# A change to a kernel

A Trainium2 kernel in Tile. Each change is traced through the code before it is run; then its result is given, and at the end why.

## The inputs

From the reference program:

~~~python
D_MODEL = 1024
BATCH = 1
SEQ = 256
DEPTH = 1
MEM_LEN = 256
POOL_WIDTH = D_MODEL // 2
POOL_WINDOWS = (2, 4, 8, 16)
POOL_GROUP = POOL_WIDTH // len(POOL_WINDOWS)
ATTN_WIDTH = D_MODEL - POOL_WIDTH
ATTN_HEAD_DIM = 64
ATTN_HEADS = ATTN_WIDTH // ATTN_HEAD_DIM
IN_WIDTH = POOL_WIDTH + 3 * ATTN_WIDTH
MOBA_BLOCK = 256
MOBA_TOPK = 3
Q_CHUNK = 16
XATTN_HEADS = 4
XATTN_HEAD_DIM = D_MODEL // XATTN_HEADS
D_FF = -(-8 * D_MODEL // (3 * 256)) * 256
DEEPNORM_ALPHA = (2.0 * DEPTH) ** 0.25
DEEPNORM_BETA = (8.0 * DEPTH) ** -0.25
LN_EPS = 1e-5
kernel_name = "hymba_pool_moba_deepnorm_layer"
_drawn_inputs = setup_inputs
def setup_inputs(seed: int = 0) -> dict:
    key = jax.random.key(seed)
    ks = jax.random.split(key, 20)
    f32 = jnp.float32
    nrm = lambda k, shape, s: jax.random.normal(k, shape, f32) * s
    L, D = DEPTH, D_MODEL
    return {
        "x": nrm(ks[0], (BATCH, SEQ, D), 1.0),
        "mem": nrm(ks[1], (BATCH, MEM_LEN, D), 1.0),
        "w_in": nrm(ks[2], (L, D, IN_WIDTH), D ** -0.5),
        "w_pool": nrm(ks[3], (L, len(POOL_WINDOWS), POOL_GROUP, POOL_GROUP), POOL_GROUP ** -0.5),
        "pool_scale": 1.0 + nrm(ks[4], (L, POOL_WIDTH), 0.02),
        "w_out": nrm(ks[5], (L, D, D), D ** -0.5 * DEEPNORM_BETA),
        "ln1_g": 1.0 + nrm(ks[6], (L, D), 0.02),
        "ln1_b": nrm(ks[7], (L, D), 0.02),
        "w_xq": nrm(ks[8], (L, D, D), D ** -0.5),
        "w_xkv": nrm(ks[9], (L, D, 2 * D), D ** -0.5),
        "w_xo": nrm(ks[10], (L, D, D), D ** -0.5 * DEEPNORM_BETA),
        "ln2_g": 1.0 + nrm(ks[11], (L, D), 0.02),
        "ln2_b": nrm(ks[12], (L, D), 0.02),
        "w_gate": nrm(ks[13], (L, D, D_FF), D ** -0.5),
        "w_up": nrm(ks[14], (L, D, D_FF), D ** -0.5),
        "w_down": nrm(ks[15], (L, D_FF, D), D_FF ** -0.5 * DEEPNORM_BETA),
        "ln3_g": 1.0 + nrm(ks[16], (L, D), 0.02),
        "ln3_b": nrm(ks[17], (L, D), 0.02),
    }
def setup_inputs(seed=0):
    import zlib
    import numpy as np
    out = dict(_drawn_inputs(seed))
    spreads = {}
    factors = {'pool_scale': 8.0,
     'ln1_b': 2.761,
     'ln2_g': 2.728,
     'ln2_b': 2.769,
     'ln3_g': 2.861,
     'ln3_b': 2.874}
    for name, (base, spread) in spreads.items():
        noise = np.random.default_rng([zlib.crc32(name.encode()), seed]).standard_normal(out[name].shape)
        drawn = base * np.exp(spread * noise) if base else spread * noise
        out[name] = __import__('jax').numpy.asarray(drawn.astype(out[name].dtype))
    for name, factor in factors.items():
        out[name] = (out[name] * factor).astype(out[name].dtype)
    return out
~~~

## The kernel

This version passes the check below. Parts that the changes do not touch are left out, as marked.

~~~python
# ... lines 1 to 4 stand in the diff
from concourse.masks import make_identity
from concourse._compat import with_exitstack
F32 = mybir.dt.float32
F32R = mybir.dt.float32r
AF = mybir.ActivationFunctionType
OP = mybir.AluOpType
AX = mybir.AxisListType
P = 128
D = 1024
S = 256
T = S // P
KD = D // P
CW = 256
# ... lines 18 to 21 left out
NFC = DFF // CW
WINDOWS = (2, 4, 8, 16)
PADW = 16
ALPHA = 2.0 ** 0.25
EPS = 1e-5
NEG = -3.0e38
RAW_BUFS, W_BUFS, LATE_BUFS = 7, 8, 1
A8_BUFS = 11
# ... lines 30 to 35 stand in the diff
LAST = DOWN[-2:]
ALL = slice(None)
CUT = 640
def r32(t):
    return t.bitcast(F32)
class Stream:
    def __init__(self, nc, raw_pool, pool):
        self.nc, self.raw_pool, self.pool = nc, raw_pool, pool
        self.fourth, self.held_raw = {}, {}
        self.src, self.raws, self.tiles, self.homes = [], [], [], []
        self.loads, self.splits = {}, {}
        self.used, self.held = 0, True
        self.pace, self.asked = 1, 0
        self.cuts, self.casts = {}, {}
        self.late, self.ahead = None, W_BUFS
    def add(self, src, parts=2):
        n = src.shape[1] // parts
        first = len(self.src)
        self.src += [src[:, i * n:(i + 1) * n, :] for i in range(parts)]
        return range(first, len(self.src))
    def add_fourth(self, src, of):
        number = len(self.src)
        self.src.append(src)
        self.fourth[number] = of
        self.held_raw[of] = number
        return number
    def before(self, number, load):
        self.loads.setdefault(number, []).append(load)
# ... lines 64 to 74 left out
                raw = self.raw_pool.tile(self.shape(i), F32, tag="raw", name=f"w{i}r")
# ... lines 76 to 86 left out
        self.late, self.ahead = (len(self.tiles), pool), W_BUFS + LATE_BUFS + 1
    def fetch_ahead(self):
        while len(self.raws) < len(self.src):
            i, done = len(self.raws), len(self.tiles)
            waiting = [j for j in range(len(self.homes), i)
# ... lines 92 to 95 left out
    def prepare(self, upto, eng=None):
        nc = self.nc
        while len(self.tiles) < min(upto, len(self.src)):
            i = len(self.tiles)
            src = self.src[i]
            for split in self.splits.pop(i, []):
                split()
            self.fetch(i + 1, nc.sync)
            raw = self.raws[i]
            shape = self.shape(i)
            pool = self.pool
            tags = [{"tag": "hi"}, {"tag": "lo"}]
            if self.late and (i - self.late[0]) % self.ahead < LATE_BUFS:
                pool = self.late[1]
            elif self.late and (i - self.late[0]) % self.ahead == LATE_BUFS:
                pool, tags = self.spare, [{"tag": "pair", "bufs": 3}] * 2
            hi = pool.tile(shape, F32R, name=f"w{i}h", **tags[0])
            lo = pool.tile(shape, F32R, name=f"w{i}l", **tags[1])
            for group in self.casts.get(i, [[slice(None)]]):
                for s in group:
                    nc.scalar.copy(hi[:, :, s], raw[:, :, s])
                if i + 1 in self.fourth:
                    self.fetch(i + 2, nc.sync)
                    nxt = self.raws[i + 1]
                    nc.vector.tensor_add(nxt[:, 0], self.raws[self.fourth[i + 1]][:, 0], nxt[:, 1])
                s = slice(group[0].start, group[-1].stop)
                (eng or nc.vector).tensor_sub(lo[:, :, s], raw[:, :, s], r32(hi[:, :, s]))
            self.tiles.append((hi, lo))
            self.fetch_ahead()
# ... lines 125 to 127 left out
    def get(self, numbers, k):
        n = self.src[numbers[0]].shape[1]
        self.prepare(numbers[k // n] + 1)
        self.asked += 1
        if not self.held and self.asked % self.pace == 0:
            self.prepare(min(self.used + self.ahead, len(self.tiles) + 1))
        return self.parts_of(numbers, k)
    def parts_of(self, numbers, k):
        n = self.src[numbers[0]].shape[1]
        hi, lo = self.tiles[numbers[k // n]]
        return hi[:, k % n, :], lo[:, k % n, :]
    def rows(self, numbers):
        return sum(self.src[i].shape[1] for i in numbers)
    def done(self, numbers, k):
        n = self.src[numbers[0]].shape[1]
        if k % n == n - 1:
            self.used += 1
# ... lines 145 to 151 stand in the diff
    dram = ctx.enter_context(tc.tile_pool(name="dram", bufs=1, space=bass.MemoryType.DRAM))
    rp = ctx.enter_context(tc.tile_pool(name="raw", bufs=RAW_BUFS, side="right"))
    wp = ctx.enter_context(tc.tile_pool(name="weights", bufs=W_BUFS))
    ap = ctx.enter_context(tc.tile_pool(name="acts", bufs=A8_BUFS))
    sp = ctx.enter_context(tc.tile_pool(name="small", bufs=3))
    pa = ctx.enter_context(tc.tile_pool(name="pacc", bufs=4, space=bass.MemoryType.PSUM))
    pb = ctx.enter_context(tc.tile_pool(name="pmisc", bufs=4, space=bass.MemoryType.PSUM))
    ctx.enter_context(tc.manual_schedule())
    early = ctx.enter_context(ExitStack())
    ep = early.enter_context(tc.tile_pool(name="early", bufs=1))
    def a8(name, dt=F32):
        return ap.tile([P, KD, S], dt, tag="a8", name=name)
    def bank(name):
        return pb.tile([P, 512], F32, tag="b", name=name)
    def accbank(name):
        return pa.tile([P, 512], F32, tag="acc", name=name)
    ws = Stream(nc, rp, wp)
    ws.spare = sp
    def cols(w, c):
        return ws.add(w[c])
    def rows(w, k0, c0, nk=1, width=D):
        return ws.add(w[k0 * P:(k0 + nk) * P, c0:c0 + width].rearrange("(k p) n -> p k n", p=P), 1)
# ... lines 174 to 183 left out
    c_v = [ws.add(block(w_qkv, (KD + i) * P * 1024, (2, 512)), 1) for i in range(KD // 2)]
    ws.cuts[0] = [(slice(0, 256), nc.scalar), (slice(256, 512), nc.scalar)]
    ws.casts[0] = [[slice(0, 128), slice(128, 256)], [slice(256, 512)]]
    c_u = [cols(w_u, c) for c in range(2)]
    c_xk = [cols(w_xk, c) for c in range(4)]
    mix_z = dram.tile([P, 2, len(MIXED), 512], F32, name="mix_z")
    mix_w = dram.tile([P, len(MIXED), 512], F32, name="mix_w")
    c_mix = [{}, {}]
    for j in range(len(MIXED)):
        c_mix[j]["y"] = ws.add(w_mix[:, 0:2, j, :], 1)[0]
        c_mix[j]["z"] = ws.add(mix_z[:, :, j, :], 1)[0]
    c_mix[0]["o"] = ws.add(w_mix[:, 3, :, :], 1)[0]
    for j in range(len(MIXED)):
        c_mix[j]["w"] = ws.add_fourth(mix_w[:, j:j + 1, :], c_mix[j]["y"])
# ... lines 198 to 204 stand in the diff
    c_dn = {}
    for j, c in enumerate(SUMMED):
        add = {"y": lambda: ws.add(w_sum[:, 0:2, j, :], 1)[0],
               "o": lambda: ws.add(w_sum[:, 3, j:min(j + 2, len(SUMMED)), :], 1)[0],
               "w": lambda: ws.add_fourth(sum_w[:, j:j + 1, :], c_dn[c]["y"]),
               "z": lambda: ws.add(sum_z[:, :, j, :], 1)[0]}
        c_dn[c] = {}
        for what in "ozyw" if c == SUMMED[-1] else "yowz" if j % 2 == 0 else "ywz":
            c_dn[c][what] = add[what]()
    for c in LAST:
        c_dn[c] = [ws.add(w_down[k * P:(k + 1) * P, :].rearrange("(k p) n -> p k n", p=P), 1)[0]
                   for k in (2 * c, 2 * c + 1)]
    xt = ap.tile([P, T, D], F32, tag="a8", name="xt")
    class Both:
        def __init__(self, name):
            self.tiles = [ap.tile([P, KD // 2, 2, S], F32R, tag="a8", name=f"{name}{i}") for i in range(2)]
        def parts(self, k, n, ts=ALL):
            t, j = self.tiles[k // 4], k % 4
            return t[:, j:j + n, 0, ts], t[:, j:j + n, 1, ts]
        def pair(self, k, ts=ALL):
            t, j = self.tiles[k // 4], k % 4
            return t[:, j, 0, ts], t[:, j, 1, ts]
        def both(self, k):
# ... lines 228 to 234 stand in the diff
    ws.homes += [home[1][:, 0:1, :], home[1][:, 1:2, :], home[1][:, 2:4, :]]
    def load_xt(k, n=2):
        nc.sync.dma_start(xr[:, k:k + n, :], block(x_t, k * P * S, (n, S)))
# ... lines 238 to 246 stand in the diff
    psc = pool_w[:, 4 * P:]
    def load_pool():
        nc.sync.dma_start(pool_w, w_pool)
    gb, gbs = {}, {}
    def load_norm(tag, i, v):
        def load():
            if i not in gbs:
                gbs[i] = ap.tile([P, 2, D], F32, tag="a8", name=f"gb{i}")
# ... lines 255 to 261 stand in the diff
        nc.sync.dma_start(mix_z, w_mix[:, 1:3])
        nc.sync.dma_start(mix_w, w_mix[:, 1])
    def load_first():
        gbs[1] = ap.tile([P, 2, D], F32, tag="a8", name="gb1")
# ... lines 266 to 274 stand in the diff
    def begin_sums(i):
        js = slice(i * THIRD, (i + 1) * THIRD)
        nc.sync.dma_start(sum_z[:, :, js], w_sum[:, 1:3, js])
    def begin_second(i):
        js = slice(i * THIRD, (i + 1) * THIRD)
        nc.sync.dma_start(sum_w[:, js], w_sum[:, 1, js])
    for i, c in enumerate((1, 2, 8)):
        ws.before(c_gu[c][0], lambda i=i: begin_sums(i))
        ws.before(c_gu[c][2], lambda i=i: begin_second(i))
    def add_to(dst, src):
        nc.gpsimd.dma_start(dst, src, accum_op=OP.add, max_dma_last_dim=8192)
    def add_quarters(i):
        js = slice(i * THIRD, (i + 1) * THIRD)
        add_to(sum_z[:, :, js], w_sum[:, 2:4, js])
        add_to(sum_w[:, js], sum_z[:, 1, js])
    ident = cp.tile([P, P], F32, name="ident")
# ... lines 291 to 307 left out
    def three(ps, w, y, start, stop, part=False):
        (wa, wb), (ya, yb) = w, y
        nc.tensor.matmul(ps, wa, ya, start=start, stop=False, skip_group_check=part)
        nc.tensor.matmul(ps, wa, yb, start=False, stop=False, skip_group_check=part)
        nc.tensor.matmul(ps, wb, ya, start=False, stop=stop, skip_group_check=part)
    def pair(hl, *ix):
        return hl[0][ix], hl[1][ix]
    def proj_both(pss, numbers, yT, group=KD):
        for k0 in range(0, KD, group):
            for k in range(k0, k0 + group):
                hi, _ = ws.get(numbers, k)
# ... lines 319 to 322 left out
            for k in range(k0, k0 + group):
                _, lo = ws.parts_of(numbers, k)
# ... lines 325 to 331 left out
    def proj_n(pss, numbers, yT, last=True):
# ... lines 333 to 338 left out
    def proj_rows(acc, chunks, get, pieces, first, last, free, again=False):
        last_k = sum(ws.rows(numbers) for numbers in chunks) - 1
        k0 = 0
        for numbers in chunks:
            nk = ws.rows(numbers)
            for t in sorted({piece[0] for piece in pieces}):
                for j in range(nk):
                    k = k0 + j
                    y = pair(get(k), ALL, slice(t * P, (t + 1) * P))
                    hi, lo = ws.get(numbers, j)
                    for piece in pieces:
                        if piece[0] == t:
                            s = slice(*piece[1:])
                            three(acc[piece], y, (hi[:, s], lo[:, s]), first and k == 0, last and k == last_k,
                                  again)
                    if free and t == pieces[-1][0]:
                        ws.done(numbers, j)
                    yield
            k0 += nk
    def run(gen, n=None):
        while n is None or n > 0:
            if next(gen, gen) is gen:
                return False
            n = None if n is None else n - 1
        return True
    def split(h, l, ps):
        nc.scalar.copy(h, ps)
        nc.vector.tensor_sub(l, ps, r32(h))
    def split_scaled(h, l, ps, scale):
        nc.scalar.mul(h, ps, scale)
        nc.vector.scalar_tensor_tensor(l, ps, scale, r32(h), op0=OP.mult, op1=OP.subtract)
    def transpose_tok(dst, tok, t, k0):
        ps = bank("tp")
        for k in range(4):
# ... lines 373 to 378 stand in the diff
        ps = bank("busy")
        spark = nc.const_aps.tensor(0.0, [P, P], F32)
        for _ in range(n):
            nc.tensor.matmul(ps[:, :P], spark, spark, start=True, stop=True)
    qk = [(accbank if i < 4 else bank)(f"pqk{i}") for i in range(8)]
    def keep_qk(i):
        dst, ps = qkT[:, i, :], qk[i]
        if i < 4:
            nc.scalar.mul(dst, ps[:, S:], HD ** -0.5)
            nc.vector.scalar_tensor_tensor(dst, ps[:, :S], HD ** -0.5, dst, op0=OP.mult, op1=OP.add)
        else:
            nc.scalar.copy(dst, ps[:, S:])
            nc.vector.tensor_add(dst, ps[:, :S], dst)
    def product_qk(k):
        x_hi, x_lo = xT.pair(k)
        first, last = k == 0, k == KD - 1
# ... lines 395 to 431 left out
        ws.before_split(c_qk[k][0], lambda k=k: split_xt(k))
# ... lines 433 to 449 left out
    ws.held = False
    for k in range(KD):
        ws.held = k >= 6
        product_qk(k)
    ws.held = False
    def exps(dst, src, mx, sign=1.0):
        sm = sp.tile([P, 2], F32, name="sm", bufs=6)
        for j in range(2):
            nc.scalar.activation(dst[:, j, :], src[:, j, :], AF.Exp, bias=mx[:, j:j + 1], scale=sign,
                                 accum_out=sm[:, j:j + 1])
        return sm
    def scaled(dst, sm):
        nc.vector.reciprocal(sm, sm)
        for j in range(2):
            nc.vector.tensor_scalar(dst[:, j, :], dst[:, j, :], sm[:, j:j + 1], None, op0=OP.mult)
    def negmax(src):
        mx = sp.tile([P, 2], F32, name="mx", bufs=6)
        nc.vector.tensor_reduce(mx, src, op=OP.max, axis=AX.X, negate=True)
        return mx
    probs = {}
    def scores(hq, t):
# ... lines 471 to 479 left out
        for j in range(2):
            pr = sp.tile([P, 2, S], F32, name="pr", bufs=PR_BUFS)[:, :, :w]
# ... lines 482 to 487 left out
        for pr, sm in todo:
            scaled(pr, sm)
    cT = ap.tile([P, 2, 4, S], F32R, tag="a8", name="cT")
    forms = ap.tile([P, len(MIXED), 8, P], F32, tag="a8", name="forms")
    pts, mixed = {}, {}
# ... lines 493 to 497 left out
    def add_forms(q, eng=nc.vector):
        eng.tensor_sub(q[..., 4:6, :], q[..., 0:2, :], q[..., 1:4:2, :])
        eng.tensor_sub(q[..., 6, :], q[..., 5, :], q[..., 0, :])
        eng.tensor_add(q[..., 7, :], q[..., 2, :], q[..., 6, :])
    def mix_forms(i):
        t = ap.tile([P, 2, 8, P], F32R, tag="a8", name=f"mix{i}")
        mixed[i] = t[:, 0], t[:, 1]
# ... lines 505 to 519 left out
    def attend(hp):
        s0, s1 = pts[hp]
        po = bank("po")
# ... lines 523 to 527 left out
        hi, lo = home_of(4 + hp)
# ... lines 529 to 545 left out
    def mix_pool(g):
        pm = bank("pm")
        nc.tensor.matmul(pm[:, :S], pool_w[:, g * P:(g + 1) * P], upad[:, g, PADW:], start=True, stop=True)
        hi, lo = home_of(g)
# ... lines 550 to 553 left out
    def do_v():
        pieces = [(t, 0, 512) for t in range(T)]
        acc = {piece: accbank("pv") for piece in pieces}
        yield from proj_rows(acc, c_v, xT.pair, pieces, True, True, True)
        for piece in pieces:
# ... lines 559 to 572 left out
        for f, ps in enumerate(pss):
            nc.scalar.copy(hi[:, f], ps[:, :S])
        for f, ps in enumerate(pss):
            nc.vector.tensor_sub(left[:, f], ps[:, :S], r32(hi[:, f]))
        for f, ps in enumerate(pss):
            nc.vector.tensor_add(lo[:, f], ps[:, S:], left[:, f])
    def do_xk():
        for c in range(4):
            pss = [accbank("pxk") for _ in range(2)]
            yield from proj_both(pss, c_xk[c], mT, KD if c else 4)
            left = sp.tile([P, 2, S], F32, name="xkl", tag="pr", bufs=PR_BUFS)
            split_both(*[y[:, 2 * c:2 * c + 2, :] for y in xkT], left, pss)
    v, u, xk = do_v(), do_u(), do_xk()
    ws.pace = 3
# ... lines 587 to 607 left out
    ws.held = True
# ... lines 609 to 611 left out
    ws.held = False
# ... lines 613 to 619 left out
    ws.pace = 2
# ... lines 621 to 626 left out
    for i in range(len(MIXED)):
        mix_forms(i)
    run(xk)
    ws.pace = 1
    early.close()
    late = ctx.enter_context(tc.tile_pool(name="late", bufs=LATE_BUFS))
    rows_of = {}
# ... lines 634 to 640 stand in the diff
            self.st = sp.tile([P, 4, 6], F32, name="st")
            self.n = 0
        def add(self, c0, c1, acc):
            self.sum(c0, c1, acc)
            self.measure(c0, c1)
        def sum(self, c0, c1, acc):
            s = slice(c0, c1)
            nc.vector.scalar_tensor_tensor(self.r[:, s], self.tok[:, s], ALPHA, acc, op0=OP.mult, op1=OP.add)
        def measure(self, c0, c1, src=None):
            nc.vector.bn_stats(self.st[:, self.n, :], self.r[:, c0:c1] if src is None else src)
            if self.n == 0:
                squares = self.st[:, 0, 2:3]
                nc.vector.tensor_scalar(squares, squares, EPS * D, None, op0=OP.add)
            self.n += 1
        def stats(self):
            self.mv = sp.tile([P, 2], F32, name="mv")
            nc.vector.bn_aggr(self.mv, self.st[:, :self.n, :])
            self.rs = sp.tile([P, 1], F32, name="rs")
            nc.gpsimd.tensor_tensor(self.rs, self.mv[:, 1:2], mhalf, op=OP.pow)
        def centre(self, c0, c1, src=None):
            s = slice(c0, c1)
            r = self.r[:, s]
            nc.vector.scalar_tensor_tensor(r, r if src is None else src, self.mv[:, 0:1], gb["g", self.i][:, s],
                                           op0=OP.subtract, op1=OP.mult)
        def scale(self, c0, c1):
            s = slice(c0, c1)
            nc.vector.scalar_tensor_tensor(self.dst[:, s], self.r[:, s], self.rs, gb["b", self.i][:, s],
                                           op0=OP.mult, op1=OP.add)
        def scale_rows(self, c0, c1):
            s = slice(c0, c1)
            nc.scalar.activation(self.dst[:, s], self.r[:, s], AF.Copy, bias=0.0, scale=self.rs)
# ... lines 672 to 677 stand in the diff
                self.centre(*half)
            for half in HALVES:
# ... lines 680 to 701 stand in the diff
                return got
    h1 = ap.tile([P, T, D], F32, tag="a8", name="h1")
# ... lines 704 to 719 stand in the diff
            ws.next()
    class Shared:
        def __init__(self, norms, m):
            self.norms, self.m = norms, m
            self.sums = [sp.tile([P, 512], F32, name=name, tag="pr", bufs=PR_BUFS) for name in ("m1", "u2", "u3")]
        def residual(self, t, half, y):
            norm, s = self.norms[t], slice(*half)
            nc.vector.scalar_tensor_tensor(norm.r[:, s], norm.tok[:, s], ALPHA, y, op0=OP.mult, op1=OP.add)
        def combine(self, *rows):
            m, (m1, u2, u3) = self.m, self.sums
            lower, upper = HALVES
            if 0 in rows:
                nc.scalar.copy(m1, m[1])
                self.residual(0, lower, m[1])
                nc.vector.tensor_add(u2, m[6], m1)
                self.residual(0, upper, m[5])
            if 1 in rows:
                nc.vector.tensor_add(u3, m[7], u2)
                self.residual(1, upper, m[5])
            for t in rows:
                r = self.norms[t].r[:, slice(*upper)]
                nc.vector.tensor_sub(r, r, (u2, u3)[t])
            if 1 in rows:
# ... lines 743 to 759 stand in the diff
        shared.combine(t)
        for half in HALVES:
            add(norm, *half, until(mix)[1])
            norm.measure(*half)
        if t == 0:
            norm.stats()
            for half in HALVES:
                norm.centre(*half)
# ... lines 768 to 773 stand in the diff
        ws.next()
    norm.finish()
    h1T = Both("h1T")
    xv = [ap.tile([P, T, D], F32R, tag="a8", name=f"xv{i}") for i in range(2)]
    def do_xv():
        acc = {piece: accbank("xv") for piece in PIECES}
        yield from proj_rows(acc, c_xv, mT.pair,
                             PIECES, True, True, True)
        for t, c0, c1 in PIECES:
            split(xv[0][:, t, c0:c1], xv[1][:, t, c0:c1], acc[t, c0, c1])
    gv = do_xv()
    run(gv, 8)
    for t in range(T):
        for k0 in (0, 4):
# ... lines 788 to 794 stand in the diff
        yield from proj_both(pss, c_xq[h], h1T)
        xqT[h] = hi, lo = [sp.tile([P, 2, S], F32R, name=f"xq{i}", tag="pr", bufs=PR_BUFS) for i in range(2)]
        left = sp.tile([P, 2, S], F32, name="xql", tag="pr", bufs=PR_BUFS)
        for f, ps in enumerate(pss):
            nc.scalar.mul(hi[:, f], ps[:, :S], 256 ** -0.5)
            nc.vector.scalar_tensor_tensor(left[:, f], ps[:, :S], 256 ** -0.5, r32(hi[:, f]),
# ... lines 801 to 808 stand in the diff
        for n, (t, kk, q, k) in enumerate(order):
# ... lines 810 to 832 stand in the diff
    xscores(0)
    run(xq[1])
    run(xq[2], 3)
    xprobs_t(0)
# ... lines 837 to 878 stand in the diff
        if c in SUMMED:
            t = (late if c == 8 else ap).tile([P, 2, 8, P], F32R, tag="a8", name=f"g{c}")
            gT[c] = t[:, 0], t[:, 1]
            return
        if not shared:
            shared.append(ap.tile([P, 2, 8, P], F32R, tag="a8", name="go"))
        j = LAST.index(c)
        gT[c] = tuple(shared[0][:, n, 4 * j:4 * j + 4] for n in range(2))
    def gated_pair(c, k, t):
        return pair(gT[c], ALL, 2 * k + t)
    sg0 = sp.tile([P, T, CW], F32, name="sg", tag="pr", bufs=PR_BUFS)
    def gated_row(t, ps):
        sg = sg0[:, t, :]
        nc.scalar.activation(sg, ps[:, :CW], AF.Silu, bias=0.0, scale=1.0)
# ... lines 893 to 900 left out
    class Gated:
        def __init__(self, c, pss):
            self.c, self.pss = c, pss
            self.forms = sp.tile([P, 8, P], F32, name="sq", tag="pair", bufs=3)
            gate = self.forms[:, 0:4].rearrange("p (f t) s -> p f (t s)", f=2)
            self.sums = [gate, sp.tile([P, 2, S], F32, name="sg", tag="pr", bufs=PR_BUFS)]
        def add(self):
            for i, y in enumerate(self.sums):
                for f in range(2):
                    ps = self.pss[2 * i + f]
                    nc.scalar.copy(y[:, f, :], ps[:, S:])
                    nc.vector.tensor_add(y[:, f, :], ps[:, :S], y[:, f, :])
        def multiply(self):
            gate, up = self.sums
            nc.scalar.activation(gate, gate, AF.Silu, bias=0.0, scale=1.0)
            nc.vector.tensor_mul(gate, gate, up)
        def split(self):
            gated_parts(self.c)
            hi, lo = gT[self.c]
            q, n = self.forms, 4
            if self.c in SUMMED:
                n = 8
                add_forms(q)
            split(hi[:, :n], lo[:, :n], q[:, :n])
# ... lines 925 to 938 stand in the diff
            ws.widen(late)
            for i in range(2):
                add_quarters(i)
        if c == 7:
            add_quarters(2)
        gu = proj_both(pss, c_gu[c], h2T, KD if c < NFC - 3 else 4)
        run(gu, 2)
        if left:
            left.multiply()
# ... lines 948 to 953 stand in the diff
        if c == NFC - 1:
            run(gu, 7)
            ws.held = True
        run(gu)
        left = Gated(c, pss)
        left.add()
    ws.held = False
    ws.next()
    def store(t, y, c0, c1, queue=nc.sync):
        queue.dma_start(out[t * P:(t + 1) * P, c0:c1], y[:, c0:c1])
    m = {n: accbank(f"m{n}") for n in (1, 2, 3, 5)}
    m |= {n: bank(f"m{n}") for n in (7, 6, 4, 0)}
# ... lines 966 to 969 left out
    def summed(c):
# ... lines 971 to 976 left out
        for what in order:
            number = c_dn[c][what]
# ... lines 979 to 985 left out
    QUARTERS = {2: (0, 0, 512), 3: (0, 512, D), 4: (1, 0, 512), 0: (1, 512, D)}
    def pieces():
        for group in (((2, 0, 512),), ((3, 0, 512),), ((4, 0, 512),), ((0, 0, 256),), ((0, 256, 512),)):
            n, c0, c1 = group[0]
# ... lines 990 to 992 left out
            for c in LAST:
                for k, number in enumerate(c_dn[c]):
                    ws.prepare(number + 1)
                    for n, c0, c1 in group:
                        t, first, _ = QUARTERS[n]
# ... lines 998 to 1014 left out
    norms = [Norm(3, t, h2[:, t, :]) for t in range(T)]
    Shared(norms, m).combine(0, 1)
    rest = [sp.tile([P, CW], F32R, name=f"rest{i}", tag="pr", bufs=PR_BUFS) for i in range(2)]
    nc.scalar.copy(rest[0], norms[1].r[:, 768:])
    dn = pieces()
    norm = norms[0]
    for half in HALVES:
# ... lines 1022 to 1025 left out
    for half in HALVES:
        norm.centre(*half)
    for half in HALVES:
# ... lines 1029 to 1031 left out
    norm = norms[1]
# ... lines 1033 to 1036 left out
    acc = until(dn)
    norm.measure(768, D, acc)
    norm.stats()
    norm.centre(768, D, acc)
    norm.centre(CUT, 768)
    norm.centre(0, CUT)
    diag = sp.tile([P, P], F32, name="diag", tag="pr", bufs=PR_BUFS)
    nc.scalar.activation(diag, ident, AF.Copy, bias=0.0, scale=norm.rs)
    ps = bank("end")[:, :D - CUT]
    nc.tensor.matmul(ps, ident, gb["b", 3][:, CUT:], start=True, stop=False)
    nc.tensor.matmul(ps, diag, norm.r[:, CUT:], start=False, stop=True)
    norm.scale(0, 512)
    store(1, norm.r, 0, 512)
    nc.scalar.copy(norm.r[:, CUT:], ps)
    store(1, norm.r, CUT, D, nc.scalar)
    norm.scale(512, CUT)
# ... lines 1053 to 1059 stand in the diff
    from concourse.bass_utils import run_bass_kernel_spmd
    nc = bacc.Bacc("TRN2", target_bir_lowering=False, num_devices=1, dynamic_dma_scratch_size=1024)
    arrays, args = {}, []
    given = {name: np.asarray(a).reshape(np.shape(a)[1:]) for name, a in inputs.items()}
    def transposed(a):
        return a.reshape(S, KD, P).transpose(2, 1, 0)
    def chunks(w):
        return w.reshape(KD, P, -1, CW).transpose(2, 1, 0, 3)
    given["w_pool"] = np.concatenate([given["w_pool"].transpose(1, 0, 2).reshape(P, 4 * P),
                                      given["pool_scale"].reshape(4, P).T], axis=1)
    def blocks(a, groups):
        a = a.reshape(-1, P, a.shape[1])
# ... lines 1072 to 1077 stand in the diff
    given["w_qkv"] = np.concatenate([first.ravel(), w_in[3 * P:, 512:1536].ravel(), blocks(w_in[:, 1536:], pairs)])
    given["w_u"], given["w_xk"] = chunks(given["w_in"][:, :512]), chunks(given["w_xkv"][:, :D])
    given["w_xq"] = chunks(given["w_xq"])
    given["w_gu"] = np.concatenate([chunks(given["w_gate"]), chunks(given["w_up"])], axis=3)
    def quarters(w, which):
# ... lines 1083 to 1088 stand in the diff
        args.append(nc.dram_tensor(f"in_{name}", a.shape, mybir.dt.from_np(a.dtype), kind="ExternalInput").ap())
    args.append(nc.dram_tensor("out_0", (S, D), F32, kind="ExternalOutput").ap())
    with tile.TileContext(nc) as tc:
        decoder_layer(tc, *args)
    r = run_bass_kernel_spmd(nc, [arrays], core_ids=[0])
    return r.results[0]["out_0"].reshape(1, S, D)
~~~

## The check

Each version is built for the chip and then run in the instruction-level simulator with its race detector on. The run must end, and the outputs must be finite and agree with the reference within bounds. A version can fail by a data race, a semaphore race, a deadlock, NaN or inf, wrong values, a read of memory that it has not written, or a refusal by the build. The simulator fills memory that was never written with NaN and refuses most reads of bytes that still belong to an earlier tile. Tile gives a tile its slot at its first write; tiles of one tag take their slots in the order in which the code first writes them, while other ready work may be reordered; a deadlock over slots is found when the kernel is built.

## Change 1, to the kernel above

~~~diff
--- before.py
+++ after.py
@@ -1,4 +1,5 @@
 from contextlib import ExitStack
+from itertools import chain
 import concourse.bass as bass
 import concourse.tile as tile
 from concourse import mybir
@@ -30,6 +31,7 @@
 PR_BUFS = 6
 BUSY = 7
 MIXED = (2, 0)
+CROSSED = (0, 1)
 SINGLE = (2, 3, 6, 7)
 DOWN = (1, 2, 3, 4, 5, 6, 7, 8, 10, 0, 9)
 SUMMED = DOWN[:-2]
@@ -145,7 +147,7 @@
 @with_exitstack
 def decoder_layer(
     ctx: ExitStack, tc: tile.TileContext, x, x_t, mem_t, w_qkv, w_u, w_pool, w_out,
-    w_mix, ln1, w_xq, w_xk, w_xkv, w_xo, ln2_g, ln2_b, w_gu, w_down, w_sum, ln3_g, ln3_b, out,
+    w_mix, ln1, w_xq, w_xk, w_xkv, w_xo, w_xs, ln2, ln2_t, w_gu, w_down, w_sum, ln3_g, ln3_b, out,
 ):
     nc = tc.nc
     cp = ctx.enter_context(tc.tile_pool(name="const", bufs=1))
@@ -198,7 +200,16 @@
     c_one = [rows(w_out, k, 0) for k in SINGLE]
     c_xv = [rows(w_xkv, k, D) for k in range(KD)]
     c_xq = [cols(w_xq, c) for c in range(4)]
-    c_xo = [rows(w_xo, k, 0) for k in range(KD)]
+    xo_z = dram.tile([P, 2, len(CROSSED), 512], F32, name="xo_z")
+    xo_w = dram.tile([P, len(CROSSED), 512], F32, name="xo_w")
+    c_xo = [{}, {}]
+    for j in range(len(CROSSED)):
+        c_xo[j]["y"] = ws.add(w_xs[:, 0:2, j, :], 1)[0]
+        c_xo[j]["z"] = ws.add(xo_z[:, :, j, :], 1)[0]
+    c_xo[0]["o"] = ws.add(w_xs[:, 3, :, :], 1)[0]
+    for j in range(len(CROSSED)):
+        c_xo[j]["w"] = ws.add_fourth(xo_w[:, j:j + 1, :], c_xo[j]["y"])
+    c_xone = [rows(w_xo, k, 0) for k in range(2 * len(CROSSED), KD)]
     c_gu = [ws.add(w_gu[c], 4) for c in range(NFC)]
     sum_z = dram.tile([P, 2, len(SUMMED), 512], F32, name="sum_z")
     sum_w = dram.tile([P, len(SUMMED), 512], F32, name="sum_w")
@@ -228,7 +239,8 @@
             return self.tiles[k // 4][:, k % 4].rearrange("p a s -> p (a s)")
     xT, mT = Both("xT"), Both("mT")
     def load_x():
-        nc.sync.dma_start(xt, x.rearrange("(t p) d -> p t d", p=P))
+        for t in range(T):
+            nc.sync.dma_start(xt[:, t, :], x[t * P:(t + 1) * P, :])
     xr = a8("xr")
     home = [ap.tile([P, 4, 512], F32, tag="a8", name=f"wr{i}") for i in range(2)]
     ws.homes = [home[0][:, n:n + 1, :] for n in range(4)]
@@ -238,9 +250,11 @@
     def split_xt(k, n=2):
         split(*xT.parts(k, n), xr[:, k:k + n, :])
     mr = []
-    def load_mem():
-        mr.append(a8("mr"))
-        nc.sync.dma_start(mr[0], mem_t)
+    def load_mem(i):
+        if not mr:
+            mr.append(a8("mr"))
+        ks = slice(4 * i, 4 * i + 4)
+        nc.sync.dma_start(mr[0][:, ks, :], mem_t[:, ks, :])
     def split_mem(k):
         split(*mT.parts(k, 4), mr[0][:, k:k + 4, :])
     pool_w = ep.tile([P, 4 * P + 4], F32, name="pool_w")
@@ -255,7 +269,8 @@
             gb[tag, i] = gbs[i][:, "gb".index(tag), :]
             nc.sync.dma_start(gb[tag, i], v[None, :].to_broadcast([P, D]))
         return load
-    ws.before(c_v[3][0], load_mem)
+    for i in range(2):
+        ws.before(c_v[3][0], lambda i=i: load_mem(i))
     ws.before(c_xk[1][0], load_pool)
     ws.before(c_mix[0]["y"], load_x)
     def begin_mix():
@@ -266,9 +281,19 @@
         nc.sync.dma_start(gbs[1], ln1[None, :, :].to_broadcast([P, 2, D]))
         gb["g", 1], gb["b", 1] = (gbs[1][:, i, :] for i in range(2))
     ws.before(c_xk[1][1], begin_mix)
+    def begin_cross():
+        for j in range(len(CROSSED)):
+            nc.sync.dma_start(xo_z[:, :, j, :], w_xs[:, 1:3, j, :])
+        nc.sync.dma_start(xo_w, w_xs[:, 1])
+    turned = cp.tile([P, 2, KD], F32, name="turned")
+    def load_second():
+        gbs[2] = ap.tile([P, 2, D], F32, tag="a8", name="gb2")
+        nc.sync.dma_start(gbs[2], ln2[None, :, :].to_broadcast([P, 2, D]))
+        gb["g", 2], gb["b", 2] = (gbs[2][:, i, :] for i in range(2))
     ws.before(c_one[0][0], load_first)
-    ws.before(c_xq[2][0], load_norm("g", 2, ln2_g))
-    ws.before(c_xo[0][0], load_norm("b", 2, ln2_b))
+    ws.before(c_one[1][0], begin_cross)
+    ws.before(c_xq[1][0], lambda: nc.sync.dma_start(turned, ln2_t))
+    ws.before(c_gu[1][0], load_second)
     ws.before(c_dn[5]["y"], load_norm("g", 3, ln3_g))
     ws.before(c_dn[5]["w"], load_norm("b", 3, ln3_b))
     THIRD = len(SUMMED) // 3
@@ -373,6 +398,15 @@
             nc.tensor.transpose(ps[:, k * P:(k + 1) * P], tok[:, (k0 + k) * P:(k0 + k + 1) * P], ident)
         ts = slice(t * P, (t + 1) * P)
         split(*dst.parts(k0, 4, ts), ps.rearrange("p (k t) -> p k t", k=4))
+    def transpose_unit(dst, tok, t, k0):
+        ps = bank("tp")
+        for k in range(4):
+            nc.tensor.transpose(ps[:, k * P:(k + 1) * P], tok[:, (k0 + k) * P:(k0 + k + 1) * P], ident)
+        y = sp.tile([P, 4, P], F32, name="turn", tag="pr", bufs=PR_BUFS)
+        for k in range(4):
+            nc.scalar.activation(y[:, k, :], ps[:, k * P:(k + 1) * P], AF.Identity,
+                                 bias=turned[:, 1, k0 + k:k0 + k + 1], scale=turned[:, 0, k0 + k:k0 + k + 1])
+        split(*dst.parts(k0, 4, slice(t * P, (t + 1) * P)), y)
     qkT = a8("qkT")
     qT, kT = qkT[:, 0:4, :], qkT[:, 4:8, :]
     def keep_busy(n):
@@ -634,7 +668,7 @@
     class Norm:
         def __init__(self, i, t, tok, dst=None):
             self.i, self.tok = i, tok
-            if t == 0:
+            if i not in rows_of:
                 rows_of[i] = ap.tile([P, T, D], F32, tag="a8", name=f"r{i}")
             self.r = rows_of[i][:, t, :]
             self.dst = self.r if dst is None else dst
@@ -672,6 +706,19 @@
         def add_bias(self, c0, c1):
             s = slice(c0, c1)
             nc.gpsimd.tensor_add(self.dst[:, s], self.dst[:, s], gb["b", self.i][:, s])
+        def unit(self):
+            shift = sp.tile([P, 1], F32, name="shift")
+            nc.vector.scalar_tensor_tensor(shift, self.mv[:, 0:1], -1.0, self.rs, op0=OP.mult, op1=OP.mult)
+            for c0, c1 in HALVES:
+                s = slice(c0, c1)
+                nc.scalar.activation(self.r[:, s], self.r[:, s], AF.Identity, bias=shift, scale=self.rs)
+        def vectors(self):
+            for c0, c1 in HALVES:
+                s = slice(c0, c1)
+                nc.vector.tensor_mul(self.r[:, s], self.r[:, s], gb["g", self.i][:, s])
+                yield
+                nc.vector.tensor_add(self.r[:, s], self.r[:, s], gb["b", self.i][:, s])
+                yield
         def finish(self):
             self.stats()
             for half in HALVES:
@@ -680,22 +727,6 @@
                 self.scale(*half)
     HALVES = ((0, 512), (512, D))
     PIECES = tuple((t, *half) for t in range(T) for half in HALVES)
-    def project(chunks, get, held, homes, pieces=PIECES):
-        acc = {piece: home("acc") for piece, home in zip(PIECES, homes)}
-        if pieces != PIECES:
-            (*_, (_, _, c), _), last = pieces, PIECES[-1]
-            acc[pieces[-2]], acc[pieces[-1]] = acc[last][:, :c - last[1]], bank("acc")[:, :last[2] - c]
-        head, rest = chunks[:-held], chunks[-held:]
-        done = sum(ws.rows(numbers) for numbers in head)
-        if head:
-            yield from proj_rows(acc, head, get, PIECES, True, pieces != PIECES, True)
-        ws.prepare(ws.used + ws.ahead)
-        ws.prepare(ws.used + ws.ahead, nc.gpsimd)
-        ws.held = True
-        for piece in pieces:
-            yield from proj_rows(acc, rest, lambda k: get(done + k), [piece], not head or piece[1] % 512 != 0, True,
-                                 piece == pieces[-1], bool(head) and pieces != PIECES)
-            yield piece, acc[last] if pieces != PIECES and piece == pieces[-2] else acc[piece]
     def until(gen):
         for got in gen:
             if got is not None:
@@ -704,16 +735,14 @@
     PLAN = {"y": ((0, 2, 2), (1, 3, 7)), "z": ((1, 5, 5), (0, 7, 4)), "w": ((0, 4, 3), (1, 6, 6))}
     mm = {n: accbank(f"m{n}") for n in (2, 3, 1, 6)}
     mm |= {n: bank(f"m{n}") for n in (5, 7, 4, 0)}
-    def mix_pairs():
-        def product(what, c, half, of, n, form):
-            number = c_mix[c][what]
-            ws.prepare(number + 1)
-            hi, lo = ws.tiles[number]
-            three(mm[n], pair(mixed[of], ALL, form), (hi[:, half], lo[:, half]), of == 0, True, True)
+    def seven(m, numbers, forms):
         for what, j in (("y", 0), ("z", 0), ("y", 1), ("z", 1), ("o", 0), ("w", 0), ("w", 1)):
             for half, of, n, form in ([(0, 0, 1, 0), (1, 1, 1, 0)] if what == "o" else
                                       [(half, j, n, form) for half, n, form in PLAN[what]]):
-                product(what, j, half, of, n, form)
+                number = numbers[j][what]
+                ws.prepare(number + 1)
+                hi, lo = ws.tiles[number]
+                three(m[n], pair(forms[of], ALL, form), (hi[:, half], lo[:, half]), of == 0, True, True)
                 ws.next()
                 yield
             ws.used += 1
@@ -743,17 +772,15 @@
                 self.residual(1, lower, u3)
     def add(norm, c0, c1, acc):
         nc.vector.tensor_add(norm.r[:, c0:c1], acc, norm.r[:, c0:c1])
-    def mix_ones():
+    def ones(m, numbers, get):
         ws.prepare(ws.used + ws.ahead)
-        ws.prepare(ws.used + ws.ahead, nc.gpsimd)
         ws.held = True
         for piece, n in zip(PIECES, (2, 3, 4, 0)):
-            yield from proj_rows({piece: mm[n]}, c_one, lambda k: (cT[:, 0, k], cT[:, 1, k]), [piece], n == 0, True,
-                                 piece == PIECES[-1], True)
-            yield piece, mm[n]
-    run(mix_pairs())
+            yield from proj_rows({piece: m[n]}, numbers, get, [piece], n == 0, True, piece == PIECES[-1], True)
+            yield piece, m[n]
+    run(seven(mm, c_mix, mixed))
     norms = [Norm(1, t, xt[:, t, :], h1[:, t, :]) for t in range(T)]
-    mix = mix_ones()
+    mix = ones(mm, c_one, lambda k: (cT[:, 0, k], cT[:, 1, k]))
     run(mix, 1)
     shared = Shared(norms, mm)
     for t, norm in enumerate(norms):
@@ -768,6 +795,8 @@
             for half in HALVES:
                 norm.scale_rows(*half)
             norm.add_bias(0, D)
+            add_to(xo_z, w_xs[:, 2:4])
+            add_to(xo_w, xo_z[:, 1])
     run(mix)
     ws.held = False
     for _ in range(2):
@@ -788,7 +817,7 @@
             transpose_tok(h1T, h1[:, t, :], t, k0)
             run(gv, 2)
     run(gv)
-    oT = (a8("oTh", F32R), a8("oTl", F32R))
+    crossed, others = {}, ap.tile([P, 2, 4, S], F32R, tag="a8", name="others")
     xqT, xpr, xpt = {}, {}, {}
     def do_xq(h):
         pss = [(bank if h == 0 else accbank)("pxq") for _ in range(2)]
@@ -801,8 +830,8 @@
                                            op0=OP.mult, op1=OP.subtract)
             nc.vector.scalar_tensor_tensor(lo[:, f], ps[:, S:], 256 ** -0.5, left[:, f],
                                            op0=OP.mult, op1=OP.add)
-    def xscores(h):
-        ps = bank("xs").rearrange("p (t s) -> p t s", t=2)
+    def xscores(h, home=None):
+        ps = (home or bank("xs")).rearrange("p (t s) -> p t s", t=2)
         q_hi, q_lo = xqT[h]
         order = [(t, kk, q_hi, k) for t in range(T) for kk in range(2) for k in xkT]
         order += [(t, kk, q_lo, xkT[0]) for t in range(T) for kk in range(2)]
@@ -810,23 +839,35 @@
             nc.tensor.matmul(ps[:, t, :], q[:, kk, t * P:(t + 1) * P], k[:, 2 * h + kk], start=n == 0,
                              stop=q is q_lo and kk == 1, skip_group_check=True)
         pr = sp.tile([P, 2, S], F32, name="xpr", tag="pr", bufs=PR_BUFS)
-        scaled(pr, exps(pr, ps, negmax(ps)))
+        sm = exps(pr, ps, negmax(ps))
+        nc.vector.reciprocal(sm, sm)
+        for t in range(T):
+            nc.scalar.activation(pr[:, t, :], pr[:, t, :], AF.Copy, bias=0.0, scale=sm[:, t:t + 1])
         xpr[h] = pr
-    def xprobs_t(h):
-        pp = bank("xpt").rearrange("p (s t) -> p s t", s=2)
+    def xprobs_t(h, home=None):
+        pp = (home or bank("xpt")).rearrange("p (s t) -> p s t", s=2)
         for s in range(2):
             for t in range(T):
                 nc.tensor.transpose(pp[:, s, t * P:(t + 1) * P], xpr[h][:, t, s * P:(s + 1) * P], ident)
         st = sp.tile([P, 2, 2, S], F32R, name="xst", tag="pair", bufs=3)
         xpt[h] = st[:, 0], st[:, 1]
         split(*xpt[h], pp)
-    def xattend(h):
-        po = bank("xo").rearrange("p (d t) -> p d t", d=2)
+    def xattend(h, home=None):
+        po = (home or bank("xo")).rearrange("p (d t) -> p d t", d=2)
         for dd in range(2):
             for s in range(2):
                 c = h * 256 + dd * P
                 three(po[:, dd, :], pair(xv, ALL, s, slice(c, c + P)), pair(xpt[h], ALL, s), s == 0, s == 1)
-        split(oT[0][:, 2 * h:2 * h + 2, :], oT[1][:, 2 * h:2 * h + 2, :], po)
+        if h in CROSSED:
+            q = sp.tile([P, 8, P], F32, name="xforms", tag="pair", bufs=3)
+            nc.scalar.copy(q[:, 0:4].rearrange("p (d t) s -> p d (t s)", d=2), po)
+            add_forms(q)
+            t = ap.tile([P, 2, 8, P], F32R, tag="a8", name=f"cross{h}")
+            crossed[h] = t[:, 0], t[:, 1]
+            split(*crossed[h], q)
+            return
+        j = 2 * (h - len(CROSSED))
+        split(others[:, 0, j:j + 2, :], others[:, 1, j:j + 2, :], po)
     xq = [do_xq(h) for h in range(XH)]
     run(xq[0])
     run(xq[1], 7)
@@ -837,42 +878,54 @@
     run(xq[2], 4)
     xscores(1)
     run(xq[2])
+    xattend(0)
     run(xq[3], 3)
     xprobs_t(1)
     run(xq[3], 4)
     xscores(2)
-    xattend(0)
+    run(xq[3], 5)
+    xattend(1)
     run(xq[3])
+    homes = [bank(f"x{i}") for i in range(4)]
+    xm = {n: accbank(f"x{n}") for n in (2, 3, 5, 7)} | {1: homes[3], 4: homes[2], 6: homes[0], 0: homes[1]}
+    xo = seven(xm, c_xo, crossed)
+    xprobs_t(2, homes[0])
+    run(xo, 2)
+    xscores(3, homes[1])
+    run(xo, 2)
+    xattend(2, homes[2])
+    run(xo, 4)
+    xprobs_t(3, homes[0])
+    run(xo, 2)
+    xattend(3, homes[1])
+    run(xo)
     h2T = Both("h2T")
-    h2 = ap.tile([P, T, D], F32, tag="a8", name="h2")
-    xo = project(c_xo, lambda k: (oT[0][:, k], oT[1][:, k]), 4, (accbank,) * 4)
-    xattend(1)
+    h2 = ap.tile([P, T, D], F32, tag="a8", name="r2")
+    rows_of[2] = h2
+    norms = [Norm(2, t, h1[:, t, :]) for t in range(T)]
+    xo = ones(xm, c_xone, lambda k: (others[:, 0, k], others[:, 1, k]))
     run(xo, 1)
-    xprobs_t(2)
-    run(xo, 2)
-    xscores(3)
-    xattend(2)
-    run(xo, 3)
-    xprobs_t(3)
-    run(xo, 2)
-    xattend(3)
-    norm = Norm(2, 0, h1[:, 0, :], h2[:, 0, :])
+    Shared(norms, xm).combine(0, 1)
+    norm = norms[0]
     for half in HALVES:
-        norm.add(*half, until(xo)[1])
-    norm.finish()
-    norm = Norm(2, 1, h1[:, 1, :], h2[:, 1, :])
+        add(norm, *half, until(xo)[1])
+        norm.measure(*half)
+    norm.stats()
+    norm.unit()
+    norm = norms[1]
     acc0 = until(xo)[1]
     warm = sp.tile([P, 40], F32, name="warm", bufs=1)[:, 0:1]
     nc.scalar.activation(warm, mhalf, AF.Silu, bias=0.0, scale=1.0)
-    run(xo, 3)
-    norm.add(*HALVES[0], acc0)
-    transpose_tok(h2T, h2[:, 0, :], 0, 0)
-    norm.add(*HALVES[1], until(xo)[1])
+    run(xo, 1)
+    add(norm, *HALVES[0], acc0)
+    norm.measure(*HALVES[0])
+    transpose_unit(h2T, h2[:, 0, :], 0, 0)
+    run(xo, 2)
+    transpose_unit(h2T, h2[:, 0, :], 0, 4)
+    add(norm, *HALVES[1], until(xo)[1])
+    norm.measure(*HALVES[1])
     norm.stats()
-    transpose_tok(h2T, h2[:, 0, :], 0, 4)
-    for half in HALVES:
-        norm.centre(*half)
-        norm.scale(*half)
+    norm.unit()
     run(xo)
     gT, shared = {}, []
     def gated_parts(c):
@@ -925,14 +978,14 @@
     first = [bank("pg") for t in range(T)]
     gu0 = proj_n({0: first[0]}, c_gu[0], h2T, False)
     run(gu0, 7)
-    transpose_tok(h2T, h2[:, 1, :], 1, 0)
+    transpose_unit(h2T, h2[:, 1, :], 1, 0)
     run(gu0)
     gated_row(0, first[0])
-    transpose_tok(h2T, h2[:, 1, :], 1, 4)
+    transpose_unit(h2T, h2[:, 1, :], 1, 4)
     ws.held = False
     run(proj_n({1: first[1]}, c_gu[0], h2T))
     gated_row(1, first[1])
-    left = None
+    left, later = None, chain(*(norm.vectors() for norm in norms))
     for c in range(1, NFC):
         pss = [(accbank if c % 2 else bank)("pg") for _ in range(4)]
         if c == 3:
@@ -948,6 +1001,7 @@
         run(gu, 2)
         if left:
             left.split()
+            run(later, 2)
         else:
             run(gu, 4)
             gated_t()
@@ -1053,7 +1107,7 @@
     store(1, norm.r, 512, CUT)
     run(dn)
 _INS = ["x", "x_t", "mem_t", "w_qkv", "w_u", "w_pool", "w_out", "w_mix", "ln1", "w_xq", "w_xk",
-        "w_xkv", "w_xo", "ln2_g", "ln2_b", "w_gu", "w_down", "w_sum", "ln3_g", "ln3_b"]
+        "w_xkv", "w_xo", "w_xs", "ln2", "ln2_t", "w_gu", "w_down", "w_sum", "ln3_g", "ln3_b"]
 def kernel(**inputs):
     import numpy as np
     import concourse.bacc as bacc
@@ -1072,6 +1126,8 @@
         return np.concatenate([a[g].transpose(1, 0, 2).ravel() for g in groups])
     w_in, pairs = given["w_in"], [[k, k + 1] for k in range(0, KD, 2)]
     given["ln1"] = np.stack([given["ln1_g"], given["ln1_b"]])
+    given["ln2"] = np.stack([given["ln2_g"], given["ln2_b"]])
+    given["ln2_t"] = given["ln2"].reshape(2, KD, P).transpose(2, 0, 1)
     given["x_t"] = blocks(given["x"].T, [[0], [1]] + pairs[1:])
     given["mem_t"] = transposed(given["mem"])
     first = w_in[:3 * P, 512:1536].reshape(3, P, 2, 512).transpose(0, 2, 1, 3)
@@ -1083,6 +1139,7 @@
         w = w.reshape(-1, 2, P, 2, 512)[list(which)]
         return np.stack([w[:, i, :, j].transpose(1, 0, 2) for i, j in ((1, 0), (1, 1), (0, 1), (0, 0))], axis=1)
     given["w_sum"], given["w_mix"] = quarters(given["w_down"], SUMMED), quarters(given["w_out"], MIXED)
+    given["w_xs"] = quarters(given["w_xo"], CROSSED)
     for name in _INS:
         a = np.ascontiguousarray(given[name])
         arrays[f"in_{name}"] = a
~~~

### Trace

1. The diff, in order.
 - `chain` is imported, and `CROSSED = (0, 1)` is added. The signature gains `w_xs, ln2, ln2_t`.
 - `c_xo` becomes y0, z0, y1, z1, o, w0, w1, plus four rows `c_xone`. DRAM tiles `xo_z` and `xo_w` are new.
 - `load_x` and `load_mem` each become two DMAs.
 - `begin_cross`, `turned` [128,2,8] and `load_second` (gb2, tag a8) are new.
 - `transpose_unit` takes a `pr` tile and a `tp` bank. `Norm` allocates rows when the key is missing and gains `unit` and `vectors`.
 - `project` goes. `seven` and `ones` generalise the mix generators.
 - `add_to(xo_z…)` is issued at row 0 of norm 1.
 - `oT` becomes `others`, `cross0`, `cross1`. The attention helpers accept a `home` bank, and the order after `xq` changes.
 - Norm 2 feeds `transpose_unit`, and `later` applies gamma and beta inside the gate loop.
 - The host adds `ln2`, `ln2_t`, `w_xs`.

2. Host layout. `quarters` stacks four [128,2,512] arrays on axis 1, so `w_xs` is [128,4,2,512]. `w_xs[:, 0:2, j, :]` is [128,2,512], and `w_xs[:, 3, :, :]` likewise. `CROSSED` picks row pairs 0-255 and 256-511, which are heads 0 and 1. `c_xone` is `range(4, 8)`, rows 512 on. `xattend` puts head 2 at j=0 and head 3 at j=2 of `others`, so `get(k)` for k=0..3 matches. `ln2.reshape(2,KD,P).transpose(2,0,1)` is [128,2,8], with feature k*128+p at [p,·,k], which is the index `transpose_unit` uses. `_INS` and the signature agree in order.

3. Is the DRAM sum written before it is fetched? `begin_cross` runs before `c_one[1][0]` is fetched, hence before the products with that row. The adds follow at t==0. The fetch of z0 is stream position c_one+21 (4 rows, 8 of xv, 8 of xq, then y0). In `ones`, `ws.used` stays at c_one until the last piece, and `prepare(used + ahead)` gives 8 tiles; 7 raw slots beyond them reach about c_one+15. Since 21 is further, `add_to` is traced first, and the tile dependency orders the later read. `xo_w` reads `xo_z[:,1]` after the first add; the Trainium skill says DMAs on one engine are not ordered, and here the tracked tile supplies the wait. Result: w1+(w2+w3), z=w1+w2 and w2+w3.

4. Fourth chunks. `add_fourth(xo_w[:, j:j+1], y)` holds y's raw tile until w. The order y,z,y,z,o,w,w equals that of `seven`'s loop, and each `what` advances `ws.used` by one. At most y0 to w1 make seven raws, matching `RAW_BUFS` 7. Parts of `fetch` are left out, so they are not judged.

5. PSUM homes. Four `homes` fill tag b; `xm` takes four acc slots, whose former holders are `pxq` tiles already consumed. Trips by hand: `xprobs_t(2, homes[0])`; two steps write m2, m3; `xscores(3, homes[1])`; two steps write m5, m7; `xattend(2, homes[2])`; four steps write m2, m3, m5, m7; `xprobs_t(3, homes[0])`; two steps write m1=homes[3]; `xattend(3, homes[1])`; the rest write m4=homes[2] and m6=homes[0]. Does any product land before its bank's earlier use ends? m4 and m6 appear only in w0, w1, after the uses of homes[2] and homes[0]. m0=homes[1] appears only in `ones`, after `xattend(3)`. Each reuse is within one tile, so reads by ScalarE and VectorE are waited on.

6. Start flags. `seven` starts when `of == 0`, so each bank starts on its first product and accumulates for of=1. m0 is in no entry of `PLAN`, and `ones` starts it with `n == 0`. For m2, m3, m4 `first` is false, so they add on. Each bank holds one group at that time, so no other group's bits are cleared.

7. Bank slots afterwards. `combine(0, 1)` consumes m1, m5, m6, m7 before `transpose_unit(…, 0, 0)` needs `tp`, and homes[0] and homes[3] are then free. `ones` still needs only m4 and m0 in tag b. Two `first` banks and `tp` fit after these go.

8. Tag a8, 11 slots. Whether xkT takes two is in a left-out line; with two, at `cross1` the count is xkT 2, h1, h1T 2, xv 2, crosses 2 = 9. Does gb2 block the sync queue? Its fetch point is `c_gu[1][0]`, 15 chunks after y0, so it comes once `used` has passed y0; h1T is free by then: xkT 2, h1, xv 2, crosses 2, others, gb2 = 9. h2 makes 10 at worst, and h2T comes when crosses, xkT and xv are finished. gb2 dies after eight `later` steps, at c=5, with go, g1..g4, h2, h2T 2 live beside it: 9. The later peak is without it.

9. Tags pr and pair. Rotating pr through hi, lo, left, xpr per head: left1 reuses hi0, read by `xscores(0)`; lo3 reuses xpr1, read by `xprobs_t(1)`; xpr3 reuses lo2, read by `xscores(2)`. All released earlier in order. Pair order is xst0, xforms0, xst1, xforms1, xst2, xst3 at 4 KiB with three slots; the fourth waits for xst0, consumed in `xattend(0)`.

10. Bytes. Raw 28, weights 64, acts 88, pr 12, pair 12, late hi/lo 8 and g8 8 KiB make 220 KiB, with ident 512 B and some 1 KiB of small tiles. `turned` and `shift` add about 160 B. With `dynamic_dma_scratch_size=1024` the space is about 223 KiB, so growth fits if no left-out tile is larger than these.

11. Norm 2 values. `unit` computes r*rs - mean*rs. `transpose_unit` applies gamma and beta per partition from `turned`, loaded before `c_xq[1][0]`. `vectors` later multiplies and adds gb2 on h2 in place. Can it overtake the transposes? They read h2 before the loop, and the tile tracks that. Eight yields at two per trip from c=2 finish at c=5, long before norm 3 reads h2. `chain` binds the norms before the name is reassigned.

12. Operands. Matmul operands are SBUF, and outputs are 512-column fp32 banks. `tensor_add(u2, m[6], m1)` has one PSUM input. `add_forms(q)` on [128,8,128] indexes the dimension `Gated` does, and (d t) matches (f t). `ones` yields four times per piece; the last piece sees 1+2 steps, then `until`, so no piece is skipped.

13. `home or bank("xs")` relies on a tile being truthy; nothing printed contradicts that. The riskiest new access is the fetch of `xo_z`, closed by `add_to(xo_z, w_xs[:, 2:4])` traced some six chunks earlier; the shared homes come next, closed by `PLAN`'s order. No fault follows from the lines, so a pass is forecast, with left-out stream lines as residual doubt.

Verdict before the run: it passes the check (chance of passing: 77 in 100).

### Result

The version passed the check.

## Why change 1 passed

A near version deadlocked:

~~~text
DeadlockException: Deadlock detected!
Tile w114r_3050 (needed by I-3051, InstDMACopy from kernel.py::79) is waiting for a slot of tag 'raw' of pool 'raw' (bufs=7); all of that tag's slots are held by w107r_2856, w108r_2870, w109r_2884, w110r_2955, w111r_2969, w112r_2983, w113r_2997.
Tile g7_3031 (needed by I-3035, InstTensorCopy from kernel.py::390) is waiting for a slot of tag 'a8' of pool 'acts' (bufs=11); all of that tag's slots are held by g1_2345, g2_2472, g3_2584, g4_2696, g5_2807, g6_2920, gb2_1797, go_2254, h2T0_1969, h2T1_1970, r2_1971.
[cut]
~~~

From that version to this one:

~~~diff
--- before.py
+++ after.py
@@ -294,5 +294,5 @@
     ws.before(c_one[1][0], begin_cross)
     ws.before(c_xq[1][0], lambda: nc.sync.dma_start(turned, ln2_t))
-    ws.before(c_gu[0][3], load_second)
+    ws.before(c_gu[1][0], load_second)
     ws.before(c_dn[5]["y"], load_norm("g", 3, ln3_g))
     ws.before(c_dn[5]["w"], load_norm("b", 3, ln3_b))
@@ -1002,5 +1002,5 @@
         if left:
             left.split()
-            run(later, 1)
+            run(later, 2)
         else:
             run(gu, 4)
~~~

The tightest place is tag `a8`, with `A8_BUFS = 11`. `load_second` puts `gb2` there, and it keeps its slot until the last read in `vectors`.

`vectors` yields four times per norm, so `later` has eight steps. With `run(later, 2)` they run at c=2, 3, 4 and 5. Split of c's parts comes one trip later, so g7 is first written at c=8. By then g1 to g6, `go`, two `h2T` tiles and `r2` hold ten slots, and g7 is the eleventh. g8 goes to the `late` pool.

In the near version `run(later, 1)` spreads the eight steps over c=2 to 9. At c=8 `left.split()` comes before that trip's step, so only six are done and `gb2` still lives. Its message lists exactly those ten plus `gb2_1797` as holders, with `g7_3031` waiting. The last reads of `gb2` are written after the split that needs g7, so no slot frees. The raw wait of `w114r_3050` is named beside it; the rest of the cycle is cut.

The near version also loaded `gb2` one chunk earlier, at `c_gu[0][3]`. Not run: either edit alone. The holder list points to the step rate. The slot rule is the check's; the count comes from code and message.

On a chip. No chip run of this version is shown, and a pass in the simulator leaves that open.

The trace in hindsight. Step 8 decided it: it ends `gb2` at c=5 and says "The later peak is without it". It did not total that peak, which is go, g1 to g7, r2 and two h2T tiles: exactly 11 of 11.

Step 9 is false in "Rotating pr through hi, lo, left, xpr per head" and "left1 reuses hi0". The code writes hi, then left, then lo, and slots go by first write, so on the step's own rotation the seventh tile is lo1. By the same count left3, not lo3, takes the slot of xpr1, and xpr3 takes that of left2, not lo2. The conclusion stands.

Step 12's "`ones` yields four times per piece" counts only the product steps; `yield piece, m[n]` is a fifth. Its conclusion that no piece is skipped stands.

Step 8's two xkT tiles, step 10's total and step 4's fetch rested on left-out lines. The pass settles step 13's doubt about `home or bank("xs")` in the simulator, and that this version builds without a slot deadlock.

To carry over. When a change defers reads of a tile in a full tag into a later loop, count the trip of its last read against the trip where that tag first needs its last slot, including the order of the two statements within that trip.
